# A change to a kernel

A Trainium2 kernel in Tile. Each change is traced through the code before it is run; then its result is given, and at the end why.

## The inputs

From the reference program:

~~~python
D_MODEL = 1024
BATCH = 1
SEQ = 256
DEPTH = 1
HEAD_DIM = 64
HEADS_DIFF = 4
HEADS_MOBA = 8
N_HEADS_TOTAL = HEADS_DIFF + HEADS_MOBA
DIFF_WIDTH = HEADS_DIFF * 2 * HEAD_DIM
MOBA_WIDTH = HEADS_MOBA * HEAD_DIM
MIX_WIDTH = DIFF_WIDTH + MOBA_WIDTH
IN_PROJ_WIDTH = 3 * MIX_WIDTH
DIFF_Q_BLOCK = 128
MOBA_BLOCK = 256
MOBA_TOPK = 3
MOBA_Q_CHUNK = 16
NUM_BUCKETS = 32
MAX_DISTANCE = 2048
N_GROUPS = 4
EXPERTS_PER_GROUP = 8
N_EXPERTS = N_GROUPS * EXPERTS_PER_GROUP
EXPERTS_PER_TOKEN = 2
EXPERT_HIDDEN = 256
DISPATCH_CHUNK = 256
RMS_EPS = 1e-6
NEG_INF = -1e30
DEPTH_2 = 2
N_A = DEPTH_2 // 2
N_B = DEPTH_2 - N_A
EXPAND = 2
D_INNER = EXPAND * D_MODEL
SSM_HEAD_DIM = 64
SSM_HEADS = D_INNER // SSM_HEAD_DIM
HEADS_PER_GROUP = SSM_HEADS // N_GROUPS
D_STATE = 128
CONV_K = 4
CONV_DIM = D_INNER + 2 * N_GROUPS * D_STATE
IN_PROJ_DIM = 2 * D_INNER + 2 * N_GROUPS * D_STATE + SSM_HEADS
CHUNK = 128
DT_MIN = 0.001
DT_MAX = 0.1
SB_HEAD_DIM = 64
SB_BLOCK = 128
def setup_inputs(seed=0):
    out = dict(first_inputs(seed))
    for name, value in second_inputs(seed + 1).items():
        if name != "x":
            out[name + "_2"] = value
    return out
def setup_inputs(seed=0):
    import zlib
    import numpy as np
    out = dict(_drawn_inputs(seed))
    spreads = {}
    factors = {'lambda_q1': 8.0,
     'moba_q_g': 3.306,
     'moba_k_g': 3.092,
     'm_conv_b_2': 6.623,
     'm_D_2': 2.779,
     'kv_norm_2': 4.254,
     'k_norm_2': 8.0,
     's_norm_2': 4.474,
     'q_norm_2': 8.0,
     'ple_norm_2': 6.426}
    for name, (base, spread) in spreads.items():
        noise = np.random.default_rng([zlib.crc32(name.encode()), seed]).standard_normal(out[name].shape)
        drawn = base * np.exp(spread * noise) if base else spread * noise
        out[name] = __import__('jax').numpy.asarray(drawn.astype(out[name].dtype))
    for name, factor in factors.items():
        out[name] = (out[name] * factor).astype(out[name].dtype)
    return out
~~~

## The kernel

This version passes the check below. Parts that the changes do not touch are left out, as marked.

~~~python
import math
from contextlib import ExitStack
import concourse.bass as bass
import concourse.tile as tile
from concourse import mybir
from concourse._compat import with_exitstack
F = mybir.dt.float32
R = mybir.dt.float32r
BF = mybir.dt.bfloat16
I32 = mybir.dt.int32
AF = mybir.ActivationFunctionType
OP = mybir.AluOpType
AX = mybir.AxisListType
PSUM = bass.MemoryType.PSUM
DRAM = bass.MemoryType.DRAM
ENG = mybir.EngineType
P = 128
SEQ = 256
D = 1024
EPS = 1e-6
NEG = -1e30
NE = 32
CAP = 32
# ... lines 24 to 29 left out
    _at += _w
SMW = _at
CS = {}
_at = 0
for _n, _w in (("le", 128), ("one", 128), ("le2", 128), ("i32", 32), ("i1", 32), ("rev", 4),
               ("before", 64)):
    CS[_n] = (_at, _at + _w)
    _at += _w
CSW = _at
# ... lines 39 to 44 stand in the diff
DELAY = 3
WARM = 10
MOE_END = 16 + 96 + 2
def merge(*parts):
    live = [[g, n, 0] for g, n in parts]
    while live:
        live.sort(key=lambda a: a[2] / a[1])
        a = live[0]
        a[2] += 1
# ... lines 54 to 64 left out
class Ring:
# ... lines 66 to 69 left out
    def add(self, name, pool, slots, bufs=None, once=False):
        self.pools[name] = (pool, bufs or slots, once)
        self.free[name] = self.free.get(name, 0) + slots
        self.fill()
    def fill(self):
        while self.issued < len(self.specs):
# ... lines 76 to 82 left out
            for part in ([slice(0, 1024), slice(1024, 2048)] if i == 0 else [slice(0, 2048)]):
                self.nc.sync.dma_start(t[:, part], self.specs[i][:, part])
# ... lines 85 to 97 left out
class Halves:
    def __init__(self, tiles):
        self.tiles = tiles
    def __getitem__(self, key):
        k = key[1]
        if isinstance(k, slice):
            return self.tiles[k.start // 4][key[0], :, key[2], key[3]]
        return self.tiles[k // 4][key[0], k % 4, key[2], key[3]]
class Dense:
    def __init__(self, nc, ring, pool, bufs, plan):
        self.nc, self.ring, self.pool, self.bufs, self.plan, self.n = nc, ring, pool, bufs, plan, 0
        self.ready, self.left, self.cur, self.half, self.behind, self.after = [], 0, None, 0, None, None
    def allow(self, units):
        self.left += 2 * units
    def refill(self):
# ... lines 113 to 115 left out
        if self.cur is None:
            self.cur, self.half = self.ring.take(), 0
        w = self.cur[:, self.half * 1024:(self.half + 1) * 1024]
        wh = self.pool.tile([P, 2, 512], R, name="wh", tag="wh", bufs=self.bufs)
        wl = self.pool.tile([P, 2, 512], R, name="wl", tag="wl", bufs=self.bufs)
# ... lines 121 to 123 left out
        if hi == "a":
            i = nc.scalar.activation(whf, w, AF.Copy)
            if self.behind:
                self.after(i, self.behind[0])
        else:
            nc.vector.tensor_copy(whf, w)
        if lo == "v":
            i = nc.vector.tensor_tensor(wl.rearrange("p a b -> p (a b)"), w, whf.bitcast(F), op=OP.subtract)
            if self.behind:
                self.after(i, self.behind[1])
        else:
            nc.gpsimd.tensor_tensor(wl.rearrange("p a b -> p (a b)"), w, whf.bitcast(F), op=OP.subtract)
        self.ready.append((wh, wl))
        self.left -= 1
        self.half += 1
        if self.half == 2:
            self.cur = None
            self.ring.issue()
    def pop(self):
        if not self.ready:
            self.refill()
        return self.ready.pop(0)
@with_exitstack
def tile_network(ctx, tc, A, out, dbg=None):
    nc = tc.nc
    dbg = dbg or {}
    pers = ctx.enter_context(tc.tile_pool(name="pers", bufs=1))
    ringp = ctx.enter_context(tc.tile_pool(name="ringp", bufs=1, reuse_waits="tile"))
    small = ctx.enter_context(tc.tile_pool(name="small", bufs=4))
# ... lines 153 to 158 stand in the diff
        i = nc.tensor.matmul(o, lhsT, rhs, **kw).ins
        key = o.tensor.name
        if key in latest:
            tc.add_manual_dep(i, latest[key], nosync, reason="order within a bank")
# ... lines 163 to 174 stand in the diff
        return ps("pv", 1)
    def pool(stack, name, side="left"):
        return stack.enter_context(tc.tile_pool(name=name, bufs=1, side=side, reuse_waits="tile"))
    def dump(name, ap):
        if name in dbg:
            nc.sync.dma_start(dbg[name], ap)
    phA, phR = ExitStack(), ExitStack()
    whl = pool(phR, "whlA", "right")
    keep = pool(phR, "keepA", "right")
    work = pool(phA, "workA")
    x = pers.tile([P, 2, D], F, name="x")
# ... lines 186 to 188 left out
    ident, gcs = idg[:, 0:P], idg[:, P:184]
# ... lines 190 to 193 left out
    moe = [A["wm"][i] for i in range(96)]
    specs = [A["wi"][i] for i in range(12)] + [A["wo"][i] for i in range(4)]
    specs += moe[:36] + [A["pw"][0]] + moe[36:60] + [A["pw"][1]] + moe[60:]
    specs += [A["m1"][i] for i in range(28)]
    specs += [A["pg"][i] for i in range(4)]
    specs += [A["ks"][i] for i in range(16)]
    specs += [A["so"][i] for i in range(4)]
    specs += [A["pg"][4 + i] for i in range(4)]
    ring = Ring(nc, specs, MOE_END)
    first = ringx.tile([P, 2, D], F, name="first", tag="wt", bufs=2)
    u1 = Halves([ringx.tile([P, 4, 2, SEQ], R, name=f"u1{i}", tag="wu", bufs=2) for i in range(2)])
    nc.sync.dma_start(x[:, 0, :], A["x"][0:P, :])
    nc.scalar.dma_start(idg, A["idg"])
    nc.sync.dma_start(x[:, 1, :], A["x"][P:2 * P, :])
    ring.add("w", ringp, 3, NKEEP)
    nc.sync.dma_start(sm, A["sm"])
    oh = work.tile([33, 384], F, name="oh", tag="wt", bufs=2)
    nc.sync.dma_start(oh, A["oh"])
    lamv = work.tile([P, 4, 64], F, name="lamv", tag="e", bufs=4)
    nc.sync.dma_start(lamv.rearrange("p a b -> p (a b)"),
                      bass.AP(tensor=A["lam"].tensor, offset=A["lam"].offset, ap=[[0, P], [1, 256]]))
    nc.sync.dma_start(cst, A["cst"])
    ring.add("w", ringp, NKEEP - 3, NKEEP)
    ring.add("wx", ringx, NMORE)
# ... lines 218 to 224 stand in the diff
    def rsqrt(ss, n, inv):
        v = small.tile([P, n], F, name="rs_v", tag=f"rs_v{n}")
        nc.vector.tensor_scalar(v, ss, inv, EPS, op0=OP.mult, op1=OP.add)
        r = small.tile([P, n], F, name="rs_r", tag=f"rs_r{n}", bufs=6)
        nc.gpsimd.tensor_tensor(r, v, mhalf.to_broadcast([P, n]), op=OP.pow)
        return r
    def row_scale(tok, junk, behind):
        ss = small.tile([P, 1], F, name="ss", tag="ss")
        after(nc.scalar.activation(junk, x[:, tok, :], AF.Square, accum_out=ss), behind)
        return rsqrt(ss, 1, 1.0 / D)
    waiting = {}
    def feed(t, c, outs, src=None):
        if t == 0:
            waiting[c] = [ps_tp(), ps_tp()]
# ... lines 239 to 241 left out
        for b in range(4):
            nc.tensor.transpose(pts[b // 2][:, b % 2 * SEQ + t * P:b % 2 * SEQ + t * P + P], src[:, b * P:(b + 1) * P],
                                ident)
        if t == 0:
            return None
        for j, dst in outs:
            for b in range(4):
                k = 4 * c + b
                p2 = pts[b // 2][:, b % 2 * SEQ:b % 2 * SEQ + SEQ]
                hi = dst[:, k, 0, :]
                i = nc.scalar.activation(hi, p2, AF.Copy, scale=gain_of(j, k))
                i2 = nc.vector.scalar_tensor_tensor(dst[:, k, 1, :], p2, gain_of(j, k), hi.bitcast(F), op0=OP.mult,
                                                    op1=OP.subtract)
        return i, i2
    def gain_of(j, k):
        return gcs[:, 8 * j + k:8 * j + k + 1]
    def new_sums():
        return small.tile([P, 4], F, name="s4", tag="s4", bufs=2)
    def squares(t, c, junk, sums, scale=1.0 / 32):
        cs = slice(512 * c, 512 * c + 512)
        nc.scalar.activation(junk, x[:, t, cs], AF.Square, scale=scale, accum_out=sums[:, 2 * t + c:2 * t + c + 1])
    def scale_of(t, r, sums, eps=EPS):
        v_ = small.tile([P, 1], F, name="v_", tag="v_")
        nc.vector.tensor_scalar(v_, sums[:, 2 * t + 1:2 * t + 2], sums[:, 2 * t:2 * t + 1], eps, op0=OP.add, op1=OP.add)
        nc.gpsimd.tensor_tensor(r, v_, mhalf, op=OP.pow)
# ... lines 267 to 273 left out
    def nat(dense, xT, groups, evac, bank=ps_dn):
        for group in groups:
            acc = [bank(), bank()]
            for ui, (c, kb) in enumerate(group):
                for hf in range(2):
                    wh, wl = dense.pop()
                    ends = ui == len(group) - 1 and hf == 1
                    for tok in range(2):
                        for k in range(2):
# ... lines 283 to 285 left out
                            mm(acc[tok], xh, wh[:, k, :], start=ui + hf + k == 0, stop=False)
                            mm(acc[tok], xh, wl[:, k, :], start=False, stop=False)
                            mm(acc[tok], xl, wh[:, k, :], start=False, stop=ends and k == 1)
                            yield
                        if ends:
                            evac(tok, c, acc[tok])
                    tick()
                    dense.refill()
    def trans(dense, xT, evac):
        acc = [ps_dn(), ps_dn()]
        for h4 in range(4):
            wh, wl = dense.pop()
            for fp in range(2):
                for k in range(2):
                    kk = 2 * h4 + k
                    for f in range(2):
                        fs = slice((2 * fp + f) * P, (2 * fp + f + 1) * P)
                        o = acc[fp][:, f * SEQ:(f + 1) * SEQ]
                        mm(o, wh[:, k, fs], xT[:, kk, 0, :], start=kk == 0 and f == 0, stop=False, skip_group_check=True)
# ... lines 305 to 311 left out
    def add_into_x(tok, c, acc):
        xs_ = x[:, tok, c * 512:(c + 1) * 512]
        nc.vector.tensor_tensor(xs_, xs_, acc, op=OP.add)
    def head_norm(p, acc, rtok, gain, dst, tok, kb, back=False):
        sq = p.tile([P, 512], F, name="sq", tag="sq", bufs=2)
        nc.scalar.activation(sq, acc, AF.Square, scale=rtok)
# ... lines 318 to 327 left out
        def turned():
            pt = ps_tp()
# ... lines 330 to 332 left out
            nc.scalar.activation(dst[:, kb:kb + 4, tok * P:(tok + 1) * P], p4[:, :, ::-1] if back else p4, AF.Copy,
                                 scale=gain)
# ... lines 335 to 367 left out
    def scores(q, k, rows, blk, b):
# ... lines 369 to 376 left out
        sums = small.tile([P, 2], F, name="sums", tag="sums")
# ... lines 378 to 385 left out
    def transposed(w):
        pt = ps_tp()
        for b in range(3):
            nc.tensor.transpose(pt[:, b * P:(b + 1) * P], w[:, b * P:(b + 1) * P], ident)
        wt = work.tile([P, 384], F, name="wt", tag="wt", bufs=2)
# ... lines 391 to 406 left out
    def diff_second(h):
        wt = transposed(W.pop(h))
# ... lines 409 to 420 left out
        nc.vector.tensor_tensor(o.rearrange("p (t d) -> p t d", t=2), pv[:, 0:SEQ].rearrange("p (t d) -> p t d", t=2),
                                r[:, :, None].to_broadcast([P, 2, P]), op=OP.mult)
        yield
        pt = ps_tp()
        for t in range(2):
            nc.tensor.transpose(pt[:, t * P:(t + 1) * P], o[:, t * P:(t + 1) * P], ident)
        yh, yl, yin = forward(h, pt)
        nc.scalar.activation(yh, yin, AF.Copy, scale=gcol[:, 3:4])
        nc.vector.scalar_tensor_tensor(yl, yin, gcol[:, 3:4], yh.bitcast(F), op0=OP.mult, op1=OP.subtract)
# ... lines 430 to 437 left out
    def moba_first(h):
        e, r = scores(qT["qm"], qT["km"], slice(64 * (h % 2), 64 * (h % 2) + 64), h // 2, bias[1 + h // 4][:, h % 4, :])
# ... lines 440 to 442 left out
    def pv_pair(pv, wt, i, v):
        rows = slice(64 * i, 64 * i + 64)
        nc.tensor.matmul(pv[rows, 0:SEQ], v[:, 0, :], wt[:, 0:SEQ], start=True, stop=False, skip_group_check=True)
        nc.tensor.matmul(pv[rows, P:SEQ], v[:, 1, :], wt[:, SEQ:384], start=False, stop=True, skip_group_check=True)
    def moba_all():
        pv = None
        for h in range(9):
            if h < 8:
                yield from moba_first(h)
            if h > 0:
# ... lines 453 to 455 left out
                if j % 2 == 0:
                    pv = ps_pv()
                pv_pair(pv, wt, j % 2, vm[:, :, j * 64:(j + 1) * 64])
                if j % 2:
                    b = 4 + j // 2
                    yh, yl, yin = forward(b, pv)
                    nc.scalar.activation(yh, yin, AF.Copy)
                    nc.vector.tensor_tensor(yl, yin, yh.bitcast(F), op=OP.subtract)
                yield
    run(proj(["kd"]))
    dramp = phA.enter_context(tc.tile_pool(name="dramA", bufs=1, space=DRAM))
    pl = ps_at()
    mm(pl[0:12, 0:384], sm[0:33, SM["rb"][0]:SM["rb"][1]], oh, start=True, stop=True)
    lrow = work.tile([12, 384], F, name="lrow", tag="wt", bufs=2)
    nc.scalar.activation(lrow, pl[0:12, 0:384], AF.Copy)
    ldram = dramp.tile([12, 384], F, name="ldram")
    nc.gpsimd.dma_start(ldram, lrow)
    def load_bias(i):
        nc.sync.dma_start(bias[i], bass.AP(tensor=ldram.tensor, offset=ldram.offset + i * 4 * 384,
# ... lines 475 to 477 left out
    lp = small.tile([P, 2, 64], F, name="lp", tag="lp", bufs=1)
    nc.vector.tensor_tensor(lp, lamv[:, 0:4:2, :], lamv[:, 1:4:2, :], op=OP.mult)
    ls2 = small.tile([P, 2], F, name="ls2", tag="ls2")
    nc.vector.tensor_reduce(ls2, lp, axis=AX.X, op=OP.add)
    le2 = small.tile([P, 2], F, name="le2", tag="le2")
# ... lines 483 to 485 left out
    nc.vector.scalar_tensor_tensor(nlam, le2[:, 1:2], -lam_init, le2[:, 0:1], op0=OP.add, op1=OP.subtract)
    nc.vector.tensor_scalar(gcol[:, 0:1], S("qg_d"), 0.125, None, op0=OP.mult)
    nc.vector.tensor_scalar(gcol[:, 1:2], S("qg_m"), 0.125, None, op0=OP.mult)
    nc.vector.tensor_scalar(gcol[:, 2:3], S("qg_s"), 0.125, None, op0=OP.mult)
    nc.vector.tensor_scalar(gcol[:, 3:4], S("sub"), 1.0 - lam_init, None, op0=OP.mult)
    run(proj(["qd", "vd"]))
    merge((proj(["km", "qm", "vm"]), 48), (diff_all(), 28))
    bias.append(work.tile([P, 4, SEQ], F, name="bias2", tag="bias", bufs=2))
    load_bias(2)
    ring.add("wq", ringx, 1)
    ring.add("wu", ringx, 2)
    merge((nat(dense, yT, [[(0, 0)], [(1, 0)]], add_into_x), 16), (moba_all(), 24))
# ... lines 498 to 519 stand in the diff
        for b in range(4):
            nc.tensor.transpose(waiting[c][b // 2][:, b % 2 * SEQ + t * P:b % 2 * SEQ + t * P + P],
                                x[:, t, (4 * c + b) * P:(4 * c + b + 1) * P], ident)
        if t == 0:
            return
        for b2 in range(2):
# ... lines 526 to 544 stand in the diff
    logits(0, 0)
    logits(1, 0)
    turn(0, 1)
    turn(1, 1)
    logits(0, 1)
# ... lines 550 to 566 stand in the diff
    iota = C("i32")
    ones_f = C("one")
    def rt_tile(shape, name):
        return ra.tile([P] + shape, F, name=name, tag=name)
    gm = rt_tile([2], "gm")
    nc.vector.tensor_reduce(gm, gl, axis=AX.X, op=OP.max)
    ohg = rt_tile([2, 4], "ohg")
    rev = C("rev")[:, None, 0:4].to_broadcast([P, 2, 4])
    for t in range(2):
        nc.vector.scalar_tensor_tensor(ohg[:, t, :], gl[:, t, :], gm[:, t:t + 1], C("rev")[:, 0:4], op0=OP.is_equal,
                                       op1=OP.mult)
    gf = rt_tile([2], "gf")
    nc.vector.tensor_reduce(gf, ohg, axis=AX.X, op=OP.max)
    nc.vector.tensor_tensor(ohg, rev, gf[:, :, None].to_broadcast([P, 2, 4]), op=OP.is_equal)
    sel = rt_tile([2, 4, 8], "sel")
    nc.vector.tensor_tensor(sel, el, ohg[:, :, :, None].to_broadcast([P, 2, 4, 8]), op=OP.mult)
    e8 = rt_tile([2, 8], "e8")
    nc.vector.tensor_reduce(e8, sel.rearrange("p t g e -> p t e g"), axis=AX.X, op=OP.add)
# ... lines 585 to 591 stand in the diff
    before = C("before").rearrange("p (e f) -> p e f", e=8)
    rank = rt_tile([2, 8], "rank")
# ... lines 594 to 610 stand in the diff
    nc.vector.tensor_tensor(pos, pc[:, 0:64].rearrange("p (t e) -> p t e", t=2), asg, op=OP.mult)
    def dispatch(g2_):
        e0 = 8 * g2_
        for t in range(2):
            i = nc.vector.tensor_tensor(disp[g2_][:, t], C("i1")[:, None, :].to_broadcast([P, 8, CAP]),
# ... lines 616 to 624 stand in the diff
    after(nc.vector.tensor_reduce(cmax, pn[:, 0:32], axis=AX.X, op=OP.max), d0)
    over = ra.tile([P, 1], I32, name="over")
    nc.vector.tensor_scalar(over, cmax, float(CAP), None, op0=OP.is_gt)
    oh1, oh2 = rt_tile([2, 8], "oh1"), rt_tile([2, 8], "oh2")
    after(nc.vector.tensor_scalar(oh1, rank, 0.0, None, op0=OP.is_equal), d0)
    after(nc.vector.tensor_scalar(oh2, rank, 1.0, None, op0=OP.is_equal), d0)
    wo1, wo2 = rt_tile([2, 8], "wo1"), rt_tile([2, 8], "wo2")
    m1, m2 = rt_tile([2], "m1"), rt_tile([2], "m2")
    after(nc.vector.tensor_reduce(m1, e8, axis=AX.X, op=OP.max), d0)
    nc.vector.tensor_tensor(wo2, e8, oh2, op=OP.mult)
    nc.vector.tensor_reduce(m2, wo2, axis=AX.X, op=OP.add)
    for t in range(2):
        nc.scalar.activation(gd[:, t, :], gd[:, t, :], AF.Exp, scale=r2[t])
    sg = rt_tile([2], "sg")
    nc.vector.tensor_reduce(sg, gd, axis=AX.X, op=OP.add)
    dm = rt_tile([2], "dm")
    nc.vector.tensor_tensor(dm, m2, m1, op=OP.subtract)
    for t in range(2):
        exps.append(nc.scalar.activation(dm[:, t:t + 1], dm[:, t:t + 1], AF.Exp, scale=r2[t]))
# ... lines 644 to 647 left out
    nc.vector.tensor_tensor(wo1, oh1, w1[:, :, None].to_broadcast([P, 2, 8]), op=OP.mult)
    nc.vector.tensor_tensor(wo2, oh2, dm[:, :, None].to_broadcast([P, 2, 8]), op=OP.mult)
    nc.vector.tensor_tensor(wo1, wo1, wo2, op=OP.add)
    we = rt_tile([2, 32], "we")
    nc.vector.tensor_tensor(we.rearrange("p t (g e) -> p t g e", g=4), ohg[:, :, :, None].to_broadcast([P, 2, 4, 8]),
                            wo1[:, :, None, :].to_broadcast([P, 2, 4, 8]), op=OP.mult)
    wov = rt_tile([2, 32], "wov")
    nc.vector.scalar_tensor_tensor(wov, pos, float(CAP), we, op0=OP.is_gt, op1=OP.mult)
    wdt = pers.tile([P, 8, 32], F, name="wdt")
    after(nc.scalar.dma_start(wdt, A["mdt"]), exps[-1])
    def overflow():
# ... lines 659 to 671 stand in the diff
                for e4 in range(4):
                    wdn = ra.tile([P, 2, 2, 512], F, name="owdn", tag="xo", bufs=1)
# ... lines 674 to 688 stand in the diff
                    nc.vector.tensor_tensor(wc, wc, wov, op=OP.mult)
                    nc.vector.tensor_reduce(w2c, wc, axis=AX.X, op=OP.add)
# ... lines 691 to 735 stand in the diff
        nc.gpsimd.dma_start(pT[i], A["pT"][:, i])
    def ple_proj(i):
        pp.append((pp0, ppool)[i].tile([P, 2, D], F, name=f"pp{i}", tag=f"pp{i}"))
# ... lines 739 to 745 stand in the diff
        ring.issue()
    load_pT(0)
    def in_turn(i):
        if "experts" in latest:
            after(i, latest["experts"])
        latest["experts"] = i
    sums = new_sums()
# ... lines 753 to 781 stand in the diff
                    in_turn(nc.tensor.matmul(po[32 * e:32 * e + 32, :], hT[:, k, 32 * e:32 * e + 32],
# ... lines 783 to 810 stand in the diff
        if g == 4:
# ... lines 812 to 817 stand in the diff
    dense.after = after
    dense.allow(len(specs) - ring.used)
    phC, phT = ExitStack(), ExitStack()
    uw = pool(ctx, "halves")
    cw = pool(phC, "workC")
    tw = pool(phT, "tmpC", "right")
    def halves(name):
        return Halves([uw.tile([P, 4, 2, SEQ], R, name=f"{name}{i}", tag=f"u{i}", bufs=1) for i in range(2)])
    u = halves("uC")
    rC = [small.tile([P, 1], F, name="rC", tag="rC") for _ in range(2)]
    for t in range(2):
        scale_of(t, rC[t], sums)
    dense.refill()
    for c in range(2):
        xn = [tw.tile([P, 512], F, name="xn", tag="xn", bufs=4) for _ in range(2)]
        for t in range(2):
            nc.vector.tensor_scalar(xn[t], x[:, t, 512 * c:512 * c + 512], rC[t], None, op0=OP.mult)
        for t in range(2):
            dense.behind = feed(t, c, [(6, u)], xn[t])
# ... lines 837 to 839 left out
    dense.behind = None
    def time_steps():
        wdh = tw.tile([P, 8, 32], R, name="wdh")
        wdl = tw.tile([P, 8, 32], R, name="wdl")
        nc.vector.tensor_copy(wdh, wdt)
        nc.vector.tensor_tensor(wdl, wdt, wdh.bitcast(F), op=OP.subtract)
        pdt = ps_at()
        H32 = slice(0, 32)
        for k in range(8):
            mm(pdt[H32, 0:SEQ], wdh[:, k, :], u[:, k, 0, :], start=k == 0, stop=False)
            mm(pdt[H32, 0:SEQ], wdh[:, k, :], u[:, k, 1, :], start=False, stop=False)
            mm(pdt[H32, 0:SEQ], wdl[:, k, :], u[:, k, 0, :], start=False, stop=k == 7)
# ... lines 852 to 854 left out
        nc.scalar.activation(dta, dta, AF.Exp, scale=-1.0)
        nc.vector.tensor_scalar(dtu, dta, 1.0, None, op0=OP.add)
        nc.scalar.activation(dtl, dtu, AF.Ln)
        nc.vector.scalar_tensor_tensor(dtd, dtu, 1.0, dta, op0=OP.subtract, op1=OP.subtract)
        nc.vector.tensor_tensor(dtl, dtl, dtd, op=OP.subtract)
        nc.vector.scalar_tensor_tensor(dts, dtr, 0.0, dtl, op0=OP.max, op1=OP.add)
        ea = small.tile([32, 1], F, name="ea", tag="ea")
# ... lines 862 to 865 left out
        pt = ps_tp()
        for t in range(2):
            nc.tensor.transpose(pt[:, 32 * t:32 * t + 32], dts[:, t * P:(t + 1) * P], ident[0:32, 0:32])
            nc.tensor.transpose(pt[:, 64 + 32 * t:96 + 32 * t], acum[:, t * P:(t + 1) * P], ident[0:32, 0:32])
        nc.vector.tensor_copy(dtn, pt[:, 0:64].rearrange("p (t h) -> p t h", t=2))
        nc.vector.tensor_copy(acn, pt[:, 64:128].rearrange("p (t h) -> p t h", t=2))
    dts = cw.tile([32, SEQ], F, name="dts")
    acum = cw.tile([32, SEQ], F, name="acum")
    dramc = phC.enter_context(tc.tile_pool(name="dramC", bufs=1, space=DRAM))
# ... lines 875 to 886 left out
    def conv(blk, dst):
        def evac(fp, acc):
            raw = raws[fp]
            nc.scalar.activation(raw[:, :, 3:3 + SEQ], acc, AF.Copy)
            v = cw.tile([P, 2, SEQ], F, name="cv", tag="cv", bufs=2)
            for f in range(2):
                b = blk + 2 * fp + f
                nc.scalar.activation(v[:, f, :], acc[:, f, :], AF.Identity, scale=cwh[:, 4 * b + 3:4 * b + 4],
# ... lines 895 to 914 left out
    def ssd(g):
# ... lines 916 to 922 left out
        for t in range(2):
            pt = ps_tp()
# ... lines 925 to 947 left out
        def second(b):
# ... lines 949 to 961 left out
            for t in range(2):
                mm(pss[:, t:t + 1], sq[:, t * P:(t + 1) * P], ones_f[:, 0:1], start=b + t == 0, stop=b == 3,
                   skip_group_check=True)
# ... lines 965 to 974 left out
    def m_out(g, then=None):
        def evac(tok, c, acc):
            xs_ = x[:, tok, c * 512:(c + 1) * 512]
# ... lines 978 to 984 left out
    sw = pool(phC, "ssdC", "right")
# ... lines 986 to 990 left out
    up, sums = halves("uP"), new_sums()
    def to_ple0(tok, c):
        feed(tok, c, [(3, up)])
        squares(tok, c, cw.tile([P, 2, SEQ], F, name="cv", tag="cv", bufs=2).rearrange("p a b -> p (a b)"), sums, 1.0 / 16)
# ... lines 995 to 1011 left out
    def junk():
        return dw_.tile([P, 512], F, name="junk", tag="junk", bufs=1)
# ... lines 1014 to 1053 left out
    def vchunk(c):
        yield from nat(dense, uk, [[(0, 0), (0, 4)]],
                       lambda tok, _, acc: nc.scalar.activation(v[:, tok, c * 512:(c + 1) * 512], acc, AF.Copy,
                                                                scale=rk[tok]))
    last_tanh = []
    def gchunk(c):
        def evac(tok, _, acc):
            th = dw_.tile([P, 512], F, name="gth", tag="pth", bufs=2)
            last_tanh.append(nc.scalar.activation(th, acc, AF.Tanh, scale=rkh[tok]))
            gt = sg_[:, tok, c * 512:(c + 1) * 512]
            nc.vector.tensor_scalar(gt, acc, rkh[tok], None, op0=OP.mult)
# ... lines 1065 to 1070 left out
    def stick_first(h):
        rows, blk = slice(64 * (h % 2), 64 * (h % 2) + 64), h // 2
        pa = ps_at()
        mm(pa[:, 0:W386], ident_r, mneg_r, start=True, stop=False, skip_group_check=True)
        mm(pa[:, 0:P], qT2[rows, blk, 0:P], kT[rows, blk, 0:P], start=False, stop=False, skip_group_check=True)
        mm(pa[:, 129:385], qT2[rows, blk, P:SEQ], kT[rows, blk, :], start=False, stop=True, skip_group_check=True)
# ... lines 1077 to 1079 left out
        act(e, e, AF.Exp, scale=-1.0)
# ... lines 1081 to 1083 left out
        w = sd.tile([P, W386], F, name="swt_", tag="sw", bufs=2)
        nc.vector.scalar_tensor_tensor(w, z, 0.0, e, op0=OP.min, op1=OP.subtract)
        cum = sd.tile([P, W386], F, name="cum", tag="cum", bufs=2)
        nc.vector.tensor_tensor_scan(cum[:, ::-1], scm[:, ::-1], sp[:, ::-1], 0.0, op0=OP.mult, op1=OP.add)
        nc.vector.tensor_tensor(w[:, 0:385], w[:, 0:385], cum[:, 1:386], op=OP.subtract)
        act(w[:, 0:385], w[:, 0:385], AF.Exp)
        WS[h] = w
    def stick(c):
        o = [None, None]
        for h in range(8 * c, 8 * c + 9):
# ... lines 1094 to 1096 left out
            if h > 8 * c:
                j = h - 1
                w = WS.pop(j)
                pt = ps_tp()
                for b, at in enumerate((0, 129, 129 + P)):
                    nc.tensor.transpose(pt[:, b * P:(b + 1) * P], w[:, at:at + P], ident)
                wt = sd.tile([P, 384], F, name="swt", tag="swt", bufs=2)
                nc.scalar.activation(wt, pt[:, 0:384], AF.Copy)
                yield
                pv = ps_pv()
                vj = v[:, :, j * 64:(j + 1) * 64]
                mm(pv[:, 0:64], wt[:, 0:P], vj[:, 0, :], start=True, stop=True)
                mm(pv[:, 64:128], wt[:, P:SEQ], vj[:, 0, :], start=True, stop=False)
                mm(pv[:, 64:128], wt[:, SEQ:384], vj[:, 1, :], start=False, stop=True)
# ... lines 1111 to 1115 left out
                if j % 2:
                    b = j // 2
                    pt = ps_tp()
                    for t in range(2):
                        nc.tensor.transpose(pt[:, t * P:(t + 1) * P], o[:, t, :], ident)
                    nc.scalar.activation(oT[:, b, 0, :], pt[:, 0:SEQ], AF.Copy)
                    nc.vector.tensor_tensor(oT[:, b, 1, :], pt[:, 0:SEQ], oT[:, b, 0, :].bitcast(F), op=OP.subtract)
# ... lines 1123 to 1129 left out
    merge((nat(dense, oT, [[(0, 0)], [(1, 0)]], add_into_x), 16), (stick(1), 25))
    dense.plan = ["av"]
    up1 = dw_.tile([P, 8, 2, SEQ], R, name="up1", tag="uk", bufs=1)
    sums = new_sums()
    def to_ple1(tok, c, acc):
        add_into_x(tok, c, acc)
        feed(tok, c, [(4, up1)])
        squares(tok, c, junk(), sums, 1.0 / 16)
    run(nat(dense, oT, [[(0, 4)], [(1, 4)]], to_ple1))
    dump("h3", x)
    def store(tok, c):
        cs = slice(c * 512, (c + 1) * 512)
# ... lines 1142 to 1147 stand in the diff
    def put(n, a):
        c[:a.shape[0], CS[n][0]:CS[n][0] + a.shape[1]] = a
    i = np.arange(P)
    le = (i[:, None] <= i[None, :]).astype(np.float32)
    put("le", le)
    put("one", np.ones((P, P), np.float32))
    put("le2", le)
    m = np.full((P, 386), NEG, np.float32)
    strict = i[None, :] < i[:, None]
# ... lines 1157 to 1166 left out
    put("before", np.broadcast_to((e[None, :] < e[:, None]).astype(np.float32).reshape(64), (P, 64)))
# ... lines 1168 to 1179 left out
def _layouts(a):
# ... lines 1181 to 1188 left out
    L = {"x": a["x"][0], **_constants()}
# ... lines 1190 to 1192 left out
    gu = cat([a["w_gate"][0], a["w_up"][0]], axis=2)
    gu = gu.reshape(8, 4, 8, P, 512).transpose(0, 2, 3, 1, 4).reshape(8, 8, P, 2048)
    dn = a["w_down"][0].reshape(8, 4, 2, P, 2, 512).transpose(0, 4, 2, 3, 1, 5).reshape(8, 4, P, 2048)
    L["wm"] = cat([gu, dn], axis=1).reshape(96, P, 2048)
    L["pw"] = a["ple_proj_2"].reshape(2, 2, P, D).transpose(0, 2, 1, 3).reshape(2, P, 2048)
# ... lines 1198 to 1207 left out
    L["ks"] = cat([kv[0], si[0], si[2], si[3], kv[2], kv[1], si[1], kv[3]])
    L["so"] = rows_first(a["s_out_2"][0])
    cols = [a["norm1_g"][0], a["kv_norm_2"], a["s_norm_2"][0], a["ple_norm_2"][0], a["ple_norm_2"][1],
            a["norm2_g"][0], a["m_norm_2"][0]]
    L["idg"] = cat([np.eye(P, dtype=np.float32)] + [g.reshape(8, P).T for g in cols], axis=1)
# ... lines 1213 to 1233 left out
def _build(L, debug=()):
    import concourse.bacc as bacc
    nc = bacc.Bacc("TRN2", target_bir_lowering=False, num_devices=1)
    A = {n: nc.dram_tensor(f"in_{n}", v.shape, F, kind="ExternalInput").ap() for n, v in L.items()}
# ... lines 1238 to 1244 left out
def kernel(**inputs):
    import numpy as np
    from concourse.bass_utils import run_bass_kernel_spmd
    L = _layouts({n: np.asarray(v) for n, v in inputs.items()})
# ... lines 1249 to 1251 left out
~~~

## The check

Each version is built for the chip and then run in the instruction-level simulator with its race detector on. The run must end, and the outputs must be finite and agree with the reference within bounds. A version can fail by a data race, a semaphore race, a deadlock, NaN or inf, wrong values, a read of memory that it has not written, or a refusal by the build. The simulator fills memory that was never written with NaN and refuses most reads of bytes that still belong to an earlier tile. Tile gives a tile its slot at its first write; tiles of one tag take their slots in the order in which the code first writes them, while other ready work may be reordered; a deadlock over slots is found when the kernel is built. The race detector takes semaphore waits and drains, with what follows from them, as order. Queue order serves between TensorE's matmuls and transposes, except in the row-tile case below; on another engine it does not order a compute instruction's write after an earlier compute instruction's read, whatever the distance. It also counts as data races, when nothing orders them, two engines on one PSUM bank and 32-partition quadrant, reads included; two matmuls from different row tiles of one tiling mode into one bank and quadrant; and two Pool instructions in which different Q7 cores both read or both write the same 16 partitions, the cores being counted from each operand's start partition. A wait on an engine's compute instruction covers its earlier compute instructions. Most reads of SBUF or PSUM bytes last written under another tensor's name are refused, padding included.

## Change 1, to the kernel above

~~~diff
--- before.py
+++ after.py
@@ -39,6 +39,7 @@
 W386 = 386
 NKEEP = 4
 NMORE = 5
+NREST = 3
 NHALF = 3
 NHALF_C = 4
 TURNS = (10, 12)
@@ -153,6 +154,8 @@
     phM = ExitStack()
     ringx = phM.enter_context(tc.tile_pool(name="ringx", bufs=1, reuse_waits="tile"))
     psum = ctx.enter_context(tc.tile_pool(name="psum", bufs=1, space=PSUM))
+    phP = ExitStack()
+    banks = [phP.enter_context(tc.tile_pool(name="banksA", bufs=1, space=PSUM, reuse_waits="tile"))]
     nosync = mybir.DependencyInfo(mybir.DependencyClass.NoSync, mybir.DependencyReason.DATA)
     latest = {}
     def mm(o, lhsT, rhs, **kw):
@@ -163,12 +166,12 @@
         latest[key] = i.name
     def after(late, early):
         tc.add_manual_dep(late.ins, early.ins.name, nosync, reason="order")
-    def ps(tag, bufs):
-        return psum.tile([P, 512], F, name=tag, tag=tag, bufs=bufs)
+    def ps(tag, bufs, pool=psum):
+        return pool.tile([P, 512], F, name=tag, tag=tag, bufs=bufs)
     def ps_dn():
-        return ps("dn", 3)
+        return ps("dn", 3, banks[0])
     def ps_at():
-        return ps("at", 2)
+        return ps("at", 2, banks[0])
     def ps_tp():
         return ps("tp", 2)
     def ps_pv():
@@ -218,7 +221,7 @@
     mhalf = pers.tile([P, 1], F, name="mhalf")
     nc.vector.memset(mhalf, -0.5)
     def keep_warm(n, behind):
-        pz = ps_pv()
+        pz = ps_tp()
         for _ in range(n):
             i = nc.tensor.matmul(pz[0:1, 0:SEQ], mhalf, mhalf.to_broadcast([P, SEQ]), start=True, stop=True).ins
             tc.add_manual_dep(i, behind, nosync, reason="order")
@@ -498,22 +501,20 @@
     phA.close()
     phB = ExitStack()
     ra = pool(phB, "workR")
+    ring.add("xo", ra, 1, once=True)
     xTr = ra.tile([P, 8, SEQ], F, name="xTr", tag="xt", bufs=1)
-    xh2 = ra.tile([P, 2, D], R, name="xh2")
-    xl2 = ra.tile([P, 2, D], R, name="xl2")
     rt = sm[:, SM["rt"][0]:SM["rt"][1]].rearrange("p (k n) -> p k n", k=8)
     for k in range(8):
         nc.vector.tensor_scalar(rt[:, k, :], rt[:, k, :], gain_of(5, k), None, op0=OP.mult)
-    pr = ps_at()
+    pr = ps_pv()
     lg = pr[:, 0:72].rearrange("p (t n) -> p t n", t=2)
     r2 = [ra.tile([P, 1], F, name=f"r2{t}") for t in range(2)]
     sums = new_sums()
     cnt_b = ra.tile([P, 2 * P], BF, name="cnt_b")
     nc.scalar.activation(cnt_b, cst[:, CS["le"][0]:CS["one"][1]], AF.Copy)
-    last_copy = []
     def add_and_square(t, c, acc):
         add_into_x(t, c, acc)
-        squares(t, c, xl2[:, t, 512 * c:512 * c + 512], sums)
+        squares(t, c, ra.tile([P, 512], F, name="junk", tag="oe", bufs=1), sums)
     def turn(t, c):
         if t == 0:
             waiting[c] = [ps_tp(), ps_tp()]
@@ -526,19 +527,13 @@
             k = 4 * c + 2 * b2
             p2 = waiting[c][b2].rearrange("p (b t) -> p b t", b=2)
             if b2:
-                last_copy[:] = [nc.vector.tensor_copy(xTr[:, k:k + 2, :], p2)]
+                nc.vector.tensor_copy(xTr[:, k:k + 2, :], p2)
             else:
                 nc.scalar.activation(xTr[:, k:k + 2, :], p2, AF.Copy)
     def logits(t, c):
         for k in range(4 * c, 4 * c + 4):
             mm(lg[:, t, :], xTr[:, k, t * P:(t + 1) * P], rt[:, k, :], start=k + t == 0, stop=k == 7,
                skip_group_check=True)
-    def route(t):
-        scale_of(t, r2[t], sums)
-        nc.scalar.activation(xh2[:, t, :], x[:, t, :], AF.Copy, scale=r2[t])
-    def low_part(t, behind, cols=slice(0, D)):
-        after(nc.vector.scalar_tensor_tensor(xl2[:, t, cols], x[:, t, cols], r2[t], xh2[:, t, cols].bitcast(F),
-                                             op0=OP.mult, op1=OP.subtract), behind)
     for i, _ in enumerate(nat(dense, yT, [[(0, 4)], [(1, 4)]], add_and_square)):
         if i in TURNS:
             turn(TURNS.index(i), 0)
@@ -550,17 +545,21 @@
     logits(1, 1)
     dump("x1", x)
     for t in range(2):
-        route(t)
-    low_part(0, last_copy[0])
+        scale_of(t, r2[t], sums)
     phR.close()
+    phP.close()
+    phP = ExitStack()
+    banks[0] = phP.enter_context(tc.tile_pool(name="banksB", bufs=1, space=PSUM, reuse_waits="tile"))
+    sums_of = [[ps(f"acc{t}{c}", 1, banks[0]) for c in range(2)] for t in range(2)]
+    def ps_gx():
+        return ps("gx", 1, banks[0])
     ppool = pool(ctx, "ppool", "right")
     ph0 = ExitStack()
     pp0 = pool(ph0, "ppool0", "right")
     mw = pool(phB, "workB")
     ring.add("pp0", pp0, 1, once=True)
     ring.add("pp1", ppool, 1, once=True)
-    ring.add("xr", mw, 1)
-    ring.add("xo", ra, 1, once=True)
+    ring.add("xr", mw, NREST)
     ring.add("xt", ra, 1, once=True)
     keep_warm(WARM, latest[pr.tensor.name])
     gl, el = lg[:, :, 0:4], lg[:, :, 4:36].rearrange("p t (g e) -> p t g e", g=4)
@@ -585,7 +584,7 @@
     gd = rt_tile([2, 4], "gd")
     nc.vector.tensor_tensor(gd, gl, gm[:, :, None].to_broadcast([P, 2, 4]), op=OP.subtract)
     def new_disp():
-        return ra.tile([P, 2, 8, CAP], R, name="disp", tag="disp", bufs=1)
+        return ra.tile([P, 2, 8, CAP], F, name="disp", tag="disp", bufs=1)
     disp = [new_disp()]
     big, eq = (disp[0][:, t, 0:4, :].rearrange("p a b -> p (a b)").rearrange("p (t e f) -> p t e f", t=2, e=8)
                for t in range(2))
@@ -594,17 +593,16 @@
     mine, other = e8[:, :, :, None].to_broadcast([P, 2, 8, 8]), e8[:, :, None, :].to_broadcast([P, 2, 8, 8])
     nc.vector.tensor_tensor(eq, other, mine, op=OP.is_equal)
     nc.vector.tensor_tensor(big, other, mine, op=OP.is_gt)
-    nc.vector.tensor_tensor(eq, eq.bitcast(F), before[:, None].to_broadcast([P, 2, 8, 8]), op=OP.mult)
-    nc.vector.tensor_tensor(big, big.bitcast(F), eq.bitcast(F), op=OP.add)
-    nc.vector.tensor_reduce(rank, big.bitcast(F), axis=AX.X, op=OP.add)
+    nc.vector.tensor_tensor(eq, eq, before[:, None].to_broadcast([P, 2, 8, 8]), op=OP.mult)
+    nc.vector.tensor_tensor(big, big, eq, op=OP.add)
+    nc.vector.tensor_reduce(rank, big, axis=AX.X, op=OP.add)
     oh12 = rt_tile([2, 8], "oh12")
     nc.vector.tensor_scalar(oh12, rank, 2.0, None, op0=OP.is_lt)
     asg = ra.tile([P, 2, 32], BF, name="asg")
     a4 = asg.rearrange("p t (g e) -> p t g e", g=4)
-    asg_ = nc.vector.tensor_tensor(a4, ohg[:, :, :, None].to_broadcast([P, 2, 4, 8]),
-                                   oh12[:, :, None, :].to_broadcast([P, 2, 4, 8]), op=OP.mult)
-    low_part(1, asg_, slice(0, 256))
-    pc = ps_at()
+    nc.vector.tensor_tensor(a4, ohg[:, :, :, None].to_broadcast([P, 2, 4, 8]),
+                            oh12[:, :, None, :].to_broadcast([P, 2, 4, 8]), op=OP.mult)
+    pc = ps_tp()
     mm(pc[:, 0:64], cnt_b[:, 0:P], asg.rearrange("p t e -> p (t e)"), start=True, stop=False, skip_group_check=True)
     mm(pc[:, 32:64], cnt_b[:, P:2 * P], asg[:, 0, :], start=False, stop=True, skip_group_check=True)
     pos = rt_tile([2, 32], "pos")
@@ -616,9 +614,7 @@
                                         pos[:, t, e0:e0 + 8, None].to_broadcast([P, 8, CAP]), op=OP.is_equal)
         return i
     d0 = dispatch(0)
-    for j in range(1, 4):
-        low_part(1, d0, slice(256 * j, 256 * j + 256))
-    pn = ps_dn()
+    pn = ps_tp()
     for t in range(2):
         mm(pn[:, 0:32], cnt_b[:, P:2 * P], asg[:, t, :], start=t == 0, stop=t == 1)
     cmax = rt_tile([1], "cmax")
@@ -659,13 +655,13 @@
         flag = nc.values_load(over[0:1, 0:1], min_val=0, max_val=1)
         with tc.If(flag > 0):
             xTr = ra.tile([P, 8, SEQ], F, name="oxTr", tag="xt", bufs=1)
-            xn = mw.tile([P, 2, D], F, name="oxn", tag="xg", bufs=1)
-            nc.vector.tensor_tensor(xn, xh2.bitcast(F), xl2.bitcast(F), op=OP.add)
-            for k in range(8):
-                pt = ps_tp()
-                for t in range(2):
-                    nc.tensor.transpose(pt[:, t * P:(t + 1) * P], xn[:, t, k * P:(k + 1) * P], ident)
-                nc.scalar.activation(xTr[:, k, :], pt[:, 0:SEQ], AF.Copy, scale=gain_of(5, k))
+            for t in range(2):
+                xn = ra.tile([P, D], F, name="oxn", tag="xg", bufs=1)
+                nc.vector.tensor_scalar(xn, x[:, t, :], r2[t], None, op0=OP.mult)
+                for k in range(8):
+                    pt = ps_tp()
+                    nc.tensor.transpose(pt[:, 0:P], xn[:, k * P:(k + 1) * P], ident)
+                    nc.scalar.activation(xTr[:, k, t * P:(t + 1) * P], pt[:, 0:P], AF.Copy, scale=gain_of(5, k))
             cnt = rt_tile([1], "cnt")
             nc.vector.memset(cnt, 0.0)
             with tc.For_i(0, 8, 1) as gv:
@@ -674,15 +670,15 @@
                     nc.gpsimd.dma_start(wdn.rearrange("p c k n -> p (c k) n"),
                                       A["wdn"][bass.ds(gv, 1), :, :, e4 * 512:(e4 + 1) * 512]
                                       .rearrange("o k p n -> p (o k) n"))
-                    pgs = [ps_at(), ps_at()]
-                    for k4 in range(2):
-                        wgu = mw.tile([P, 4, 512], F, name="owgu", tag="xg", bufs=1)
-                        nc.gpsimd.dma_start(wgu, A["wgu"][bass.ds(gv, 1), 4 * k4:4 * k4 + 4, :, e4 * 512:(e4 + 1) * 512]
+                    pgs = [ps_pv(), ps_gx()]
+                    for k2 in range(4):
+                        wgu = ra.tile([P, 2, 512], F, name="owgu", tag="xg", bufs=1)
+                        nc.gpsimd.dma_start(wgu, A["wgu"][bass.ds(gv, 1), 2 * k2:2 * k2 + 2, :, e4 * 512:(e4 + 1) * 512]
                                           .rearrange("o k p n -> p (o k) n"))
                         for t in range(2):
-                            for k in range(4):
-                                mm(pgs[t], xTr[:, 4 * k4 + k, t * P:(t + 1) * P], wgu[:, k, :],
-                                   start=k4 + k == 0, stop=k4 == 1 and k == 3)
+                            for k in range(2):
+                                mm(pgs[t], xTr[:, 2 * k2 + k, t * P:(t + 1) * P], wgu[:, k, :],
+                                   start=k2 + k == 0, stop=k2 == 3 and k == 1)
                     wc = rt_tile([2, 32], "wc")
                     w2c = rt_tile([2], "w2c")
                     nc.vector.tensor_scalar(wc, iota[:, None, :].to_broadcast([P, 2, 32]), cnt, None, op0=OP.is_equal)
@@ -691,45 +687,57 @@
                     nc.vector.tensor_scalar(cnt, cnt, 1.0, None, op0=OP.add)
                     for t in range(2):
                         pg_ = pgs[t]
-                        sl = mw.tile([P, 256], F, name="osl", tag="sl", bufs=1)
+                        sl = ra.tile([P, 256], F, name="osl", tag="sl", bufs=1)
                         nc.scalar.activation(sl, pg_[:, 0:256], AF.Silu)
                         nc.vector.tensor_tensor(sl, sl, pg_[:, 256:512], op=OP.mult)
                         pt = ps_tp()
                         for k in range(2):
                             nc.tensor.transpose(pt[:, k * P:(k + 1) * P], sl[:, k * P:(k + 1) * P], ident)
-                        hT = mw.tile([P, 2, P], F, name="ohT", tag="hT", bufs=1)
+                        hT = ra.tile([P, 2, P], F, name="ohT", tag="hT", bufs=1)
                         nc.scalar.activation(hT, pt[:, 0:SEQ].rearrange("p (k t) -> p k t", k=2), AF.Copy)
                         for c in range(2):
-                            po = ps_dn()
+                            po = ps_tp()
                             for k in range(2):
                                 mm(po, hT[:, k, :], wdn[:, c, k, :], start=k == 0, stop=k == 1)
-                            xs_ = x[:, t, c * 512:(c + 1) * 512]
-                            nc.vector.scalar_tensor_tensor(xs_, po, w2c[:, t:t + 1], xs_, op0=OP.mult, op1=OP.add)
+                            oe = ra.tile([P, 512], F, name="ooe", tag="oe", bufs=1)
+                            nc.scalar.activation(oe, po, AF.Copy, scale=w2c[:, t:t + 1])
+                            mm(sums_of[t][c], ident, oe, start=False, stop=False, skip_group_check=True)
+    def slots(g, t):
+        return disp[g // 2][:, t, 4 * (g % 2):4 * (g % 2) + 4, :]
     def combine_T(g):
-        dw = mw.tile([P, 2, 4, CAP], F, name="dw", tag="dw", bufs=1)
-        nc.vector.tensor_tensor(dw, disp[g // 2][:, :, 4 * (g % 2):4 * (g % 2) + 4, :].bitcast(F),
+        dw = ra.tile([P, 2, 4, CAP], F, name="dw", tag="dw", bufs=1)
+        nc.vector.tensor_tensor(dw, disp[g // 2][:, :, 4 * (g % 2):4 * (g % 2) + 4, :],
                                 we[:, :, 4 * g:4 * g + 4, None].to_broadcast([P, 2, 4, CAP]), op=OP.mult)
         pt = ps_tp()
         for t in range(2):
             nc.tensor.transpose(pt[:, t * P:(t + 1) * P], dw[:, t].rearrange("p e c -> p (e c)"), ident)
-        cmb = mw.tile([P, 2, P], R, name="cmb", tag="cmb", bufs=1)
+        cmb = ra.tile([P, 2, P], F, name="cmb", tag="cmb", bufs=1)
         nc.vector.tensor_scalar(cmb.rearrange("p t s -> p (t s)"), pt[:, 0:SEQ], 0.0, None, op0=OP.is_gt)
         sw = small.tile([P, 1], F, name="sw", tag="sw")
         nc.vector.tensor_reduce(sw, pt[:, 0:SEQ], axis=AX.X, op=OP.add)
         return cmb, sw
-    def gather(g2_, j, xg):
-        pg_ = ps_at()
-        for b in range(2):
-            ks = slice((2 * j + b) * P, (2 * j + b + 1) * P)
-            for pi, part in enumerate((xh2, xl2)):
-                for t in range(2):
-                    mm(pg_[:, b * SEQ:(b + 1) * SEQ], part[:, t, ks],
-                       disp[g2_][:, t].rearrange("p e c -> p (e c)"),
-                       start=t + pi == 0, stop=t + pi == 2)
-        nc.vector.tensor_scalar(xg[:, 2 * j, :], pg_[:, 0:SEQ], gain_of(5, 2 * j), None, op0=OP.mult)
-        nc.scalar.activation(xg[:, 2 * j + 1, :], pg_[:, SEQ:512], AF.Copy, scale=gain_of(5, 2 * j + 1))
+    def gather(g, j, xg):
+        pg_ = ps_gx()
+        for b in range(4):
+            ks = slice((4 * j + b) * P, (4 * j + b + 1) * P)
+            for t in range(2):
+                mm(pg_[:, b * P:(b + 1) * P], x[:, t, ks], slots(g, t).rearrange("p e c -> p (e c)"),
+                   start=b + t == 0, stop=t == 1, skip_group_check=True)
+        for b in range(4):
+            k = 4 * j + b
+            if b % 2:
+                nc.scalar.activation(xg[:, k, :], pg_[:, b * P:(b + 1) * P], AF.Copy, scale=gain_of(5, k))
+            else:
+                nc.vector.tensor_scalar(xg[:, k, :], pg_[:, b * P:(b + 1) * P], gain_of(5, k), None, op0=OP.mult)
+    def slot_scale(g):
+        pt = ps_tp()
+        for t in range(2):
+            mm(pt[:, 0:1], slots(g, t).rearrange("p e c -> p (e c)"), r2[t], start=t == 0, stop=t == 1)
+        rs = small.tile([P, 1], F, name="rs", tag="rs")
+        nc.vector.tensor_copy(rs, pt[:, 0:1])
+        return rs
     def new_xg():
-        return mw.tile([P, 8, 2 * P], F, name="xg", tag="xg", bufs=1)
+        return ra.tile([P, 8, P], F, name="xg", tag="xg", bufs=1)
     pp, pT = [], []
     def load_pT(i):
         pT.append(ra.tile([P, 2, SEQ], F, name="pT", tag="pT", bufs=1))
@@ -739,7 +747,7 @@
         w = ring.take().rearrange("p (k n) -> p k n", k=2)
         for t in range(2):
             for c in range(2):
-                pp_ = ps_dn()
+                pp_ = ps_gx()
                 for k in range(2):
                     mm(pp_, pT[i][:, k, t * P:(t + 1) * P], w[:, k, c * 512:(c + 1) * 512], start=k == 0, stop=k == 1)
                 nc.scalar.activation(pp[i][:, t, c * 512:(c + 1) * 512], pp_, AF.Copy, scale=0.5)
@@ -753,29 +761,28 @@
     xg = new_xg()
     gather(0, 0, xg)
     for g in range(8):
-        xs0 = (g % 2) * P
         pgu = ps_pv()
         for k in range(8):
-            if g == 0 and k % 2 == 0 and k < 6:
-                gather(0, k // 2 + 1, xg)
+            if g + k == 0:
+                gather(0, 1, xg)
             w = ring.take()
             for e in range(4):
-                in_turn(nc.tensor.matmul(pgu[32 * e:32 * e + 32, :], xg[:, k, xs0 + 32 * e:xs0 + 32 * e + 32],
+                in_turn(nc.tensor.matmul(pgu[32 * e:32 * e + 32, :], xg[:, k, 32 * e:32 * e + 32],
                                          w[:, e * 512:(e + 1) * 512], start=k == 0, stop=k == 7,
                                          skip_group_check=True, tile_position=(0, 32 * e)))
             ring.issue()
-        sl = mw.tile([P, 256], F, name="sl", tag="sl", bufs=1)
-        nc.scalar.activation(sl, pgu[:, 0:256], AF.Silu)
-        nc.vector.tensor_tensor(sl, sl, pgu[:, 256:512], op=OP.mult)
+        rs = slot_scale(g)
+        sl = ra.tile([P, 256], F, name="sl", tag="sl", bufs=1)
+        nc.scalar.activation(sl, pgu[:, 0:256], AF.Silu, scale=rs)
+        nc.vector.scalar_tensor_tensor(sl, pgu[:, 256:512], rs, sl, op0=OP.mult, op1=OP.mult)
         cmb, sw = combine_T(g)
         pt = ps_tp()
         for k in range(2):
             nc.tensor.transpose(pt[:, k * P:(k + 1) * P], sl[:, k * P:(k + 1) * P], ident)
-        hT = mw.tile([P, 2, P], F, name="hT", tag="hT", bufs=1)
+        hT = ra.tile([P, 2, P], F, name="hT", tag="hT", bufs=1)
         nc.vector.tensor_copy(hT, pt[:, 0:SEQ].rearrange("p (k t) -> p k t", k=2))
         for c in range(2):
-            ohl = mw.tile([P, 2, 512], R, name="ohl", tag="ohl", bufs=1)
-            po = ps_dn()
+            po = ps_tp()
             for k in range(2):
                 w = ring.take()
                 for e in range(4):
@@ -783,28 +790,26 @@
                                              w[:, e * 512:(e + 1) * 512], start=k == 0, stop=k == 1,
                                              skip_group_check=True, tile_position=(0, 32 * e)))
                 ring.issue()
-            oh_, ol_ = ohl[:, 0, :], ohl[:, 1, :]
-            nc.scalar.activation(oh_, po, AF.Copy, scale=sw)
-            nc.vector.scalar_tensor_tensor(ol_, po, sw, oh_.bitcast(F), op0=OP.mult, op1=OP.subtract)
+            oe = ra.tile([P, 512], F, name="oe", tag="oe", bufs=1)
+            nc.scalar.activation(oe, po, AF.Copy, scale=sw)
             for t in range(2):
-                pc_ = ps_dn()
-                mm(pc_, cmb[:, t, :], oh_, start=True, stop=False)
-                mm(pc_, cmb[:, t, :], ol_, start=False, stop=True)
-                add_into_x(t, c, pc_)
+                mm(sums_of[t][c], cmb[:, t, :], oe, start=g == 0, stop=g == 7, skip_group_check=True)
                 if g == 7:
-                    squares(t, c, xl2[:, t, 512 * c:512 * c + 512], sums)
+                    add_into_x(t, c, sums_of[t][c])
+                    squares(t, c, xg[:, 0:4, :].rearrange("p a b -> p (a b)"), sums)
+            if g < 7 and c == 0:
+                if g % 2:
+                    disp.append(new_disp())
+                    dispatch(g // 2 + 1)
+                xg = new_xg()
+                for j in range(2):
+                    gather(g + 1, j, xg)
         if g == 1:
             latest.clear()
             overflow()
             latest.clear()
             ring.add("xo", ra, 1)
             ring.add("xt", ra, 1)
-        if g % 2 and g < 7:
-            xg = new_xg()
-            disp.append(new_disp())
-            dispatch(g // 2 + 1)
-            for j in range(4):
-                gather(g // 2 + 1, j, xg)
         if g == 2:
             ple_proj(0)
             load_pT(1)
@@ -812,6 +817,9 @@
             ple_proj(1)
     phB.close()
     phM.close()
+    phP.close()
+    phP = ExitStack()
+    banks[0] = phP.enter_context(tc.tile_pool(name="banksC", bufs=1, space=PSUM, reuse_waits="tile"))
     dump("x2", x)
     whl = pool(ctx, "whlC")
     dense = Dense(nc, ring, whl, NHALF_C, ["av"])
@@ -1142,6 +1150,7 @@
         nc.sync.dma_start(out[tok * P:(tok + 1) * P, cs], x[:, tok, cs])
     run(ple(1, up1, sums, store))
     phD.close()
+    phP.close()
 def _constants():
     import numpy as np
     c = np.zeros((P, CSW), np.float32)
~~~

### Trace

**Step 1. The diff, hunk by hunk.**
- `NREST = 3` is added; it counts ring slots.
- PSUM splits: `psum` keeps `tp` and `pv`; a closable pool `banks[0]` holds `dn` (3) and `at` (2).
- `keep_warm` takes a `tp` bank instead of `pv`.
- Routing: `xh2`, `xl2`, `route` and `low_part` go; `ring.add("xo", ra, 1, once=True)` moves earlier; `pr` moves from `at` to `pv`; the squares junk becomes tag `oe`.
- `phP` is closed and reopened as `banksB`, with four `acc{t}{c}` tiles and `gx`; ring `xr` gets `NREST` slots in `workB`.
- `disp` becomes F, its bitcasts go, and `pc` and `pn` move to `tp`.
- `overflow`: `oxn` is [P, D] in `ra` tag `xg`, `owgu` is [P, 2, 512] in the same tag, PSUM comes from `pv`, `gx` and `tp`, and results go into `sums_of` by an identity matmul.
- `combine_T`, `gather`, `slot_scale`, `new_xg`: tiles move to `ra`; `xg` becomes [P, 8, P], for one g.
- `ple_proj` uses `gx`.
- Expert loop: `sl` is scaled by `rs`, sums stay in PSUM over g, and the dispatch and gather of g+1 move to the `c == 0` trip.
- `banksC` is opened after the experts, and `phP` closes at the end.

**Step 2. Bank count.** `tp` 2 + `pv` 1 = 3. `banksA` has 3 + 2 = 5, `banksB` has 4 + 1 = 5, `banksC` again 5. Each phase totals 8 banks of [P, 512] F, which is 2 KiB each. That fits exactly.

**Step 3. Does `pr` in `pv` block the first expert group?** `pr` is written by `logits` and read through `gl` and `el` by `gm`, `ohg`, `sel` and `gd`. None of these reads needs `pgu`. The first `pgu = ps_pv()` comes after them in the code, so the single slot is returned. `keep_warm` no longer touches `pv`; its `pz` in `tp` comes after the four `waiting` tiles, whose readers are the `xTr` copies. `pc` and `pn` follow, read by `pos` and `cmax`. No circle appears among these.

**Step 4. Are the flags in the new `gather` sound?** The bank is cut into b = 0..3, columns 0:128 up to 384:512. Only b=0, t=0 has `start=b + t == 0`. The Trainium skill's page on PSUM says that such a matmul clears the bits of the whole 2 KiB bank over the written quadrants. At b=1, t=0 the columns therefore have clear bits and are overwritten; t=1 then adds. The same holds through b=3. All are on TensorE in one bank, and `mm` adds an order through `latest`. The arithmetic is right.

**Step 5. Do the running sums survive g = 0..7?** Each `sums_of[t][c]` owns a bank. g=0 has `start=g == 0`, g=1 to 7 add, and g=7 stops and is read by `add_into_x`. The overflow matmul has `start=False` and comes after g=1, when the bits are set. `slot_scale` puts r2 into slot order: slot s sums disp[t, s]·r2[t] over the tokens, at most one of which matches. Since `xg` is now unnormalised, `scale=rs` inside Silu and `rs` on the up half restore the scale. Values agree.

**Step 6. Is `disp` replaced too early?** Tag `disp` has one slot. At g=1, c=0 `disp.append(new_disp())` comes after `slot_scale(1)` and `combine_T(1)`, and `gather(1, ...)` ran at g=0, c=0. So disp[0] has no later reader. `dispatch(1)` then serves g=2 and g=3. The trips g=3 and g=5 repeat this with indices 2 and 3; at g=7 nothing is made.

**Step 7. Slot life of tag `xg`, by hand.** `new_xg` is `ra.tile([P, 8, P], F, name="xg", tag="xg", bufs=1)`: 8·128·4 = 4096 bytes, one slot.
- Before the loop: X0 is made and gathered (j=0, then j=1 at k=0).
- g=0: eight trips of matmuls read X0. At c=0 X1 is made; X0's readers stand earlier in the code, so the slot is free.
- g=1: X1 is read by the matmuls into `pgu`. At c=0 `xg = new_xg()` makes X2, and `gather(2, 0, xg)` and `gather(2, 1, xg)` write it. X2 now holds the only slot, and its readers are the matmuls of g=2.
- Still g=1, after the c loop: `if g == 1:` calls `overflow()`.

Inside, `xn = ra.tile([P, D], F, name="oxn", tag="xg", bufs=1)` asks for the same pool, tag and single slot. Its first write, `nc.vector.tensor_scalar(xn, x[:, t, :], r2[t], ...)`, must have X2 released. In the old order the `xg = new_xg()` of this trip stood after the `overflow()` call, so only dead tiles stood before `oxn`. The move to `c == 0` reverses that.

**Step 8. Can X2's readers be scheduled ahead of the conditional block?** They are `in_turn(nc.tensor.matmul(pgu[...], xg[:, k, ...], ...))` at g=2. Their output is a new `ps_pv()` tile, tag `pv`, one slot. `overflow` makes its own tile of that tag first: `pgs = [ps_pv(), ps_gx()]`. Tiles of a tag are first written in code order, so g=2's `pgu` waits until the overflow's `pv` tile was written and released. That tile's matmuls read `xTr`, filled from `oxn`, and `owgu`, also of tag `xg`.

The chain closes: `oxn` waits for X2's release; that waits for the g=2 matmuls; those wait for the `pv` slot behind the overflow's tile; that tile is written only after `oxn`. The block is also a discrete unit, so g=2 instructions cannot be put between its own. No ordering breaks the circle.

**Step 9. Does the flag spare it?** `with tc.If(flag > 0)` is decided at run time, but the slot is assigned when the kernel is scheduled at build time. The instructions inside are traced whatever `over` holds. The cycle is therefore there for every input.

**Step 10. Remaining places.** Of the other shared tags in `overflow`, four were tested for the same pattern: `sl`, `hT` and `oe` belong to g=1 instructions that precede the call, and `gx` was last used by gather(2, 1), whose readers into X2 also precede it. They close. At g=7 `squares` writes `xg[:, 0:4, :]`, 512 columns of the tile last made at g=6; its readers are earlier and it needs no new slot. `ple_proj` at g=2 takes `gx` after gather and after the overflow. For SBUF, `xh2` and `xl2` give back 16 KiB, `xg` 4 KiB, and `ohl` 4 KiB against 2 for `oe`, while `xr` takes two more 8 KiB slots; growth is not apparent, and the full total cannot be formed from the printed lines.

**Step 11. Weighing.** The arithmetic, the banks and the `disp` slot hold. The `xg` slot does not: X2 is live across a block that demands its one slot before X2's readers may run. This is certain on every schedule and met while the kernel is built, ahead of any simulated race or value. The forecast is a deadlock over the slot of tag `xg`.

Verdict before the run: it deadlocks (chance of passing: 4 in 100).

### Result

The version deadlocked.

~~~text
DeadlockException: Deadlock detected!
Tile pT_2337 (needed by I-2338, InstDMACopy from kernel.py::744) is waiting for a slot of tag 'pT' (without tag= or offset=, a tile's tag is its name) of pool 'workR' (bufs=1); all of that tag's slots are held by pT_1515.
Tile dw_2396 (needed by I-2397, InstTensorTensor from kernel.py::709) is waiting for a slot of tag 'dw' (without tag= or offset=, a tile's tag is its name) of pool 'workR' (bufs=1); all of that tag's slots are held by dw_2243.
Tile disp_2427 (needed by I-2428, InstTensorTensor from kernel.py::613) is waiting for a slot of tag 'disp' (without tag= or offset=, a tile's tag is its name) of pool 'workR' (bufs=1); all of that tag's slots are held by disp_1757.
Tile oxn_1820 (needed by I-1818, BassTileConditionalBlock from kernel.py::656) is waiting for a slot of tag 'xg' of pool 'workR' (bufs=1); all of that tag's slots are held by xg_1760.
Tile w59_2191 (needed by I-2192, InstDMACopy from kernel.py::85) is waiting for a slot of tag 'wx' of pool 'ringx' (bufs=5); all of that tag's slots are held by w40_1568, w50_1692, w54_1751, w55_1792, w56_1798.
Tile w60_2197 (needed by I-2198, InstDMACopy from kernel.py::85) is waiting for a slot of tag 'w' of pool 'ringp' (bufs=4); all of that tag's slots are held by w41_1574, w44_1592, w48_1671, w49_1682.
Tile w61_2203 (needed by I-2204, InstDMACopy from kernel.py::85) is waiting for a slot of tag 'wt' of pool 'ringx' (bufs=2); all of that tag's slots are held by w42_1580, w43_1586.
Tile w64_2221 (needed by I-2222, InstDMACopy from kernel.py::85) is waiting for a slot of tag 'wq' of pool 'ringx' (bufs=1); all of that tag's slots are held by w45_1621.
Tile w65_2227 (needed by I-2228, InstDMACopy from kernel.py::85) is waiting for a slot of tag 'wu' of pool 'ringx' (bufs=2); all of that tag's slots are held by w46_1627, w47_1665.
[cut]
~~~

## Trying a fix

Step 7 found this fault, and steps 8 and 9 close the circle: oxn_1820, needed by conditional block I-1818 (line 656), waits for the one slot of tag 'xg' in pool 'workR', held by xg_1760, the tile gathered for g=2. The change's early new_xg() is at fault only at g=1, before overflow().

~~~diff
--- before.py
+++ after.py
@@ -802,7 +802,8 @@
                     disp.append(new_disp())
                     dispatch(g // 2 + 1)
-                xg = new_xg()
-                for j in range(2):
-                    gather(g + 1, j, xg)
+                if g != 1:
+                    xg = new_xg()
+                    for j in range(2):
+                        gather(g + 1, j, xg)
         if g == 1:
             latest.clear()
@@ -811,4 +812,7 @@
             ring.add("xo", ra, 1)
             ring.add("xt", ra, 1)
+            xg = new_xg()
+            for j in range(2):
+                gather(g + 1, j, xg)
         if g == 2:
             ple_proj(0)
~~~

At g=1 only dead tiles of tag xg now stand before oxn, and the gather for g=2 follows the block; disp[1] is already filled. Calling overflow() earlier would instead meet the live hT, sl or pgu tiles. No tile, bank or byte is added. The remaining risk is a fault that the deadlock hid: a race around the conditional block, a ring slot, or values on the new PSUM sums. None is apparent in the printed lines, so a pass is likelier than not. Chance of passing: 77 in 100.

The patched version passed the check.

The run confirms that the deadlock is gone, and the check found no fault behind it; the patched version was not run on a chip. The patch cures the fault and adds no more order than needed. It gives up one overlap: at g=1 the gather for g=2 can no longer run during the `c == 1` trip. The early `dispatch(1)` stays, and the printed lines show no other place to mend.

## Why change 1 failed

The rule that decides is that tiles of one tag are first written in code order, so a live tile may not stand ahead of a conditional block that needs its one slot if its readers wait on that block. Here the readers wait through tag `pv`, by the code: the printed message names the wait for the `xg` slot, not this return edge. Before the change, `xg = new_xg()` stood after `overflow()` in the trip, under `if g % 2 and g < 7:`, and that place was what protected these lines.

On a chip. The build stops while the instructions are being ordered, so no program exists and nothing reaches a chip.

The trace in hindsight. The forecast was right. Step 7 decided it by finding the live `xg` tile of g=2 ahead of `overflow()`; step 8 closed the circle through `pv`, which the printed part of the message does not confirm. The message bears out step 9: the block waits as one conditional instruction while building, whatever the flag holds. The patched version keeps the PSUM split, the running sums and the new `gather`, so steps 2, 4 and 5 stand. It also keeps the early `disp` at g=1, so step 6 holds in a run that passed. Step 10 could not form the SBUF total; the patched version, which adds no tile, settles that it fits.

To carry over. When a change moves the making of a tile ahead of a conditional block that uses the same one-slot tag, check whether that tile's readers have to wait for the block, for instance because they need a slot that the block takes first.
